# A change to a kernel

A Trainium2 kernel in Tile for eight cores. Each change is traced through the code before it is run; then its result is given, and at the end why.

## The inputs

From the reference program:

~~~python
D_MODEL = 1024
BATCH = 1
SEQ = 512
DEPTH = 1
HEAD_DIM = 64
DIL_GROUPS = ((128, 1), (512, 4), (2048, 16))
N_DIL_GROUPS = 3
HEADS_PER_GROUP = 8
DIL_WIDTH = N_DIL_GROUPS * HEADS_PER_GROUP * HEAD_DIM
DIL_OUT = HEADS_PER_GROUP * HEAD_DIM
DIFF_HEADS = D_MODEL // (2 * HEAD_DIM)
DIFF_QK = DIFF_HEADS * 2 * HEAD_DIM
DIFF_V = DIFF_HEADS * 2 * HEAD_DIM
BLK = 128
NUM_BUCKETS = 32
MAX_DISTANCE = 2048
N_BIAS_HEADS = N_DIL_GROUPS * HEADS_PER_GROUP + DIFF_HEADS
IN_WIDTH = 3 * DIL_WIDTH + 2 * DIFF_QK + DIFF_V + 2 * D_MODEL
PEER_HEADS = 8
PEER_DQ = 256
PEER_DK = PEER_DQ // 2
N_KEYS = 128
N_EXPERTS = N_KEYS * N_KEYS
PEER_TOPK = 16
PEER_CHUNK = 128
NORM_EPS = 1e-6
SUBLN_EPS = 1e-5
NEG_INF = -1e30
kernel_name = 'hybrid_dilated_diff_peer_block'
_drawn_inputs = setup_float32
def setup_float32(seed: int = 0) -> dict:
    key = jax.random.key(0)
    ks = jax.random.split(key, 21)
    f32 = jnp.float32
    def nrm(k, shape, std):
        return jax.random.normal(k, shape, f32) * std
    x = nrm(ks[0], (BATCH, SEQ, D_MODEL), 1.0)
    c = nrm(ks[1], (BATCH, D_MODEL), 1.0)
    w_ada = nrm(ks[2], (DEPTH, D_MODEL, 6 * D_MODEL), 0.5 * D_MODEL ** -0.5)
    b_ada = nrm(ks[3], (DEPTH, 6 * D_MODEL), 0.02)
    norm1_g = 1.0 + nrm(ks[4], (DEPTH, D_MODEL), 0.02)
    norm2_g = 1.0 + nrm(ks[5], (DEPTH, D_MODEL), 0.02)
    w_in = nrm(ks[6], (DEPTH, D_MODEL, IN_WIDTH), D_MODEL ** -0.5)
    w_proj_a = nrm(ks[7], (DEPTH, DIL_OUT, D_MODEL), DIL_OUT ** -0.5)
    w_proj_b = nrm(ks[8], (DEPTH, DIFF_V, D_MODEL), DIFF_V ** -0.5)
    w_out = nrm(ks[9], (DEPTH, D_MODEL, D_MODEL), D_MODEL ** -0.5)
    lam_q1 = nrm(ks[10], (DEPTH, HEAD_DIM), 0.1)
    lam_k1 = nrm(ks[11], (DEPTH, HEAD_DIM), 0.1)
    lam_q2 = nrm(ks[12], (DEPTH, HEAD_DIM), 0.1)
    lam_k2 = nrm(ks[13], (DEPTH, HEAD_DIM), 0.1)
    subln_g = 1.0 + nrm(ks[14], (DEPTH, 2 * HEAD_DIM), 0.02)
    rel_bias = nrm(ks[15], (NUM_BUCKETS, N_BIAS_HEADS), 0.5)
    peer_wq = nrm(ks[16], (DEPTH, D_MODEL, PEER_HEADS * PEER_DQ), D_MODEL ** -0.5)
    peer_subkeys = nrm(ks[17], (DEPTH, 2, N_KEYS, PEER_DK), PEER_DK ** -0.5)
    peer_u = nrm(ks[18], (DEPTH, N_EXPERTS, D_MODEL), D_MODEL ** -0.5)
    peer_v = nrm(ks[19], (DEPTH, N_EXPERTS, D_MODEL), PEER_HEADS ** -0.5)
    final_g = 1.0 + nrm(ks[20], (D_MODEL,), 0.02)
    return {'x': x, 'c': c, 'w_ada': w_ada, 'b_ada': b_ada, 'norm1_g': norm1_g, 'norm2_g': norm2_g,
            'w_in': w_in, 'w_proj_a': w_proj_a, 'w_proj_b': w_proj_b, 'w_out': w_out,
            'lam_q1': lam_q1, 'lam_k1': lam_k1, 'lam_q2': lam_q2, 'lam_k2': lam_k2, 'subln_g': subln_g,
            'rel_bias': rel_bias, 'peer_wq': peer_wq, 'peer_subkeys': peer_subkeys,
            'peer_u': peer_u, 'peer_v': peer_v, 'final_g': final_g}
def setup_float32(seed=0):
    import zlib
    import numpy as np
    out = dict(_drawn_inputs(seed))
    spreads = {}
    factors = {'b_ada': 3.475,
     'norm1_g': 8.0,
     'norm2_g': 23.494,
     'lam_q1': 200.0,
     'lam_q2': 41.864,
     'lam_k2': 22.992,
     'subln_g': 24.827,
     'final_g': 23.102}
    for name, (base, spread) in spreads.items():
        noise = np.random.default_rng([zlib.crc32(name.encode()), seed]).standard_normal(out[name].shape)
        drawn = base * np.exp(spread * noise) if base else spread * noise
        out[name] = __import__('jax').numpy.asarray(drawn.astype(out[name].dtype))
    for name, factor in factors.items():
        out[name] = (out[name] * factor).astype(out[name].dtype)
    return out
def setup_inputs():
    return {k: jnp.asarray(v).astype(jnp.bfloat16) for k, v in setup_float32(0).items()}
~~~

## The kernel

This version passes the check below. Parts that the changes do not touch are left out, as marked.

~~~python
import math
import ml_dtypes
import numpy as np
import concourse.bass as bass
from concourse import mybir
BF = mybir.dt.bfloat16
HF = mybir.dt.float16
F32 = mybir.dt.float32
U32 = mybir.dt.uint32
ACT = mybir.ActivationFunctionType
ALU = mybir.AluOpType
AX = mybir.AxisListType
GROUPS = [list(range(8))]
N_BUCKETS = 32
MASK_ROW = 32
def input_shard_spec():
    allc = ("core_a", "core_b", "hbm")
    return {
        "w_ada": (None, None, allc),
        "b_ada": (None, allc),
        "peer_u": (None, allc, None),
        "peer_v": (None, allc, None),
    }
def _bucket(dist):
    d = np.maximum(dist, 0)
    ratio = np.log(np.maximum(d, 1).astype(np.float32) / np.float32(16)).astype(np.float32) / np.float32(math.log(128.0))
    large = np.minimum(16 + (ratio * np.float32(16)).astype(np.int32), 31)
    return np.where(d < 16, d, large)
def _bias_onehot():
    cols = []
    d = 511 - np.arange(639)
# ... lines 32 to 42 left out
def kernel(tc, ins, outs):
    nc = tc.nc
    x, c, w_in = ins["x"], ins["c"], ins["w_in"]
    out = outs[0]
    sp = nc.sync.partition_id()
    acp = nc.scalar.partition_id()
    oh_np = _bias_onehot()
    NB = oh_np.shape[1]
# ... lines 51 to 56 left out
    iota_dram = nc.inline_tensor(np.tile(np.arange(128, dtype=np.float32)[None], (128, 1)), name="iota128")
    scr = nc.dram_tensor("bias_scr", [4, NB], BF)
    with (
        tc.sbuf_pool(name="glob", bufs=1) as gp,
        tc.psum_pool(name="ps", bufs=1) as pp,
    ):
        def ps(shape=(128, 512), dt=F32, tag="big"):
            return pp.tile(list(shape), dt, name=tag, tag=tag, bufs={"big": 3, "S": 2, "pt": 2, "o": 1}[tag])
        eyes = gp.tile([128, 384], BF, name="eyes")
        eyeh = gp.tile([128, 128], HF, name="eyeh")
        eyef = gp.tile([128, 128], F32, name="eyef")
        iot = gp.tile([128, 128], F32, name="iot")
        ones = gp.tile([128, 128], BF, name="ones")
        uT = gp.tile([128, 8, 2048], BF, name="uT", tag="uT")
        wsh = gp.tile([128, 8, 256], HF, name="wsh")
        wsl = gp.tile([128, 8, 256], BF, name="wsl")
        mod_all = gp.tile([128, 8, 6], F32, name="mod_all")
        x2T = gp.tile([128, 8, 64], F32, name="x2T")
        n2g = gp.tile([128, 8], BF, name="n2g")
        fg = gp.tile([128, 8], BF, name="fg")
        A2 = gp.tile([128, 8], F32, name="A2")
        skT = gp.tile([128, 2, 128], BF, name="skT")
        xhat = gp.tile([128, 2, 8, 4, 64], HF, name="xhat")
# ... lines 80 to 84 left out
        with tc.sbuf_pool(name="ph1", bufs=1) as p1:
            csb = p1.tile([128, 8], BF, name="csb")
            nc.sync.dma_start(out=csb[:], in_=c[0].rearrange("(b p) -> p b", p=128))
            nc.gpsimd.dma_start(out=eyes[:], in_=eye_dram[:, :])
            xnat = p1.tile([128, 4, 1024], BF, name="xnat", tag="xnat")
            for n in range(4):
                (nc.scalar, nc.sync)[n % 2].dma_start(out=xnat[:, n], in_=x[0][128 * n:128 * n + 128, :])
            wada = p1.tile([128, 8, 768], BF, name="wada", tag="wo")
            wav = ins["w_ada"][0].rearrange("(b p) n -> p b n", p=128)
            for hh in range(2):
                (nc.scalar, nc.sync)[hh].dma_start(out=wada[:, 4 * hh:4 * hh + 4], in_=wav[:, 4 * hh:4 * hh + 4])
            bada = p1.tile([128, 6], BF, name="bada")
            nc.gpsimd.dma_start(out=bada[:], in_=ins["b_ada"][0].rearrange("(b p) -> p b", p=128))
            n1g = p1.tile([128, 8], BF, name="n1g")
            nc.gpsimd.dma_start(out=n1g[:], in_=ins["norm1_g"][0].rearrange("(b p) -> p b", p=128))
            ohs = p1.tile([33, NB], BF, name="ohs")
            nc.gpsimd.dma_start(out=ohs[:], in_=oh_dram[:, :])
            relb = p1.tile([33, 4], BF, name="relb")
            relc = p1.tile([33, 4], BF, name="relc")
            nc.vector.memset(relb[:], -1e30)
            nc.sync.dma_start(
                out=relb[0:32, :].unsqueeze(2),
                in_=ins["rel_bias"][:, :].rearrange("b (g h) -> b g h", g=4)[:, :, bass.ds(sp, 1)],
            )
            wA = p1.tile([128, 8, 9, 64], BF, name="wA")
            wD = p1.tile([128, 8, 3, 128], BF, name="wD")
            wg = p1.tile([128, 8, 2, 128], BF, name="wg")
            wAv = w_in[0][:, 0:4608].rearrange("(b p) (e c) -> p b e c", p=128, e=9)
            wDv = w_in[0][:, 4608:7680].rearrange("(b p) (e c) -> p b e c", p=128, e=3)
            wgv = w_in[0][:, 7680:9728].rearrange("(b p) (g n) -> p b g n", p=128, g=2)
            for e in range(3):
                nc.sync.dma_start(out=wD[:, :, e, :], in_=wDv[:, :, e, bass.ds(sp * 128, 128)])
            VE, AE = mybir.EngineType.DVE, mybir.EngineType.Activation
            with tc.manual_schedule(engines={VE, AE}):
                th = p1.tile([128, 8], F32, name="th")
                cond = p1.tile([128, 8], F32, name="cond")
                ch = p1.tile([128, 8, 2], BF, name="ch")
                ssq = p1.tile([128, 4], F32, name="ssq")
                rn = p1.tile([128, 4], F32, name="rn")
                mhalf = p1.tile([128, 4], F32, name="mhalf")
                permf = p1.tile([128, 128], F32, name="permf")
                nc.vector.memset(mhalf[:], -0.5)
                nc.vector.memset(ones[:], 1.0)
                nc.scalar.activation(th[:], csb[:], ACT.Tanh, scale=0.5)
                nc.vector.scalar_tensor_tensor(cond[:], th[:], 1.0, csb[:], op0=ALU.add, op1=ALU.mult)
                nc.vector.tensor_scalar(cond[:], cond[:], 0.5, None, op0=ALU.mult)
                nc.vector.tensor_copy(ch[:, :, 0], cond[:])
                nc.vector.tensor_tensor(ch[:, :, 1], cond[:], ch[:, :, 0], op=ALU.subtract)
                for n in range(4):
                    if n % 2:
                        junk = p1.tile([128, 1024], BF, name="junk", tag="t2", bufs=1)
                        nc.scalar.activation(junk[:], xnat[:, n, :], ACT.Square, accum_out=ssq[:, n:n + 1])
                    else:
                        junkv = p1.tile([128, 1024], BF, name="junkv", tag="t1", bufs=1)
                        nc.vector.scalar_tensor_tensor(junkv[:], xnat[:, n, :], 1.0, xnat[:, n, :], op0=ALU.mult, op1=ALU.mult, accum_out=ssq[:, n:n + 1])
                nc.vector.tensor_scalar(ssq[:], ssq[:], 1.0 / 1024, 1e-6, op0=ALU.mult, op1=ALU.add)
                nc.gpsimd.tensor_tensor(rn[:], ssq[:], mhalf[:], op=ALU.pow)
                nc.vector.tensor_copy(permf[:], perm_b)
                nc.vector.tensor_copy(eyef[:], ident)
                nc.vector.tensor_copy(eyeh[:], ident)
                rexp = p1.tile([128, 4, 128], F32, name="rexp", tag="t1", bufs=1)
                nc.vector.tensor_copy(rexp[:], rn[:].unsqueeze(2).to_broadcast([128, 4, 128]))
                pts = []
                for db in range(8):
                    pt = ps(tag=("S", "pt", "S", "pt", "big", "big", "S", "pt")[db])
                    for n in range(4):
                        nc.tensor.matmul(pt[:, 128 * n:128 * n + 128], lhsT=xnat[:, n, 128 * db:128 * db + 128], rhs=perm_b, start=True, stop=True)
                    pts.append(pt)
                prb = ps(tag="big")
                for n in range(4):
                    nc.tensor.matmul(prb[:, 128 * n:128 * n + 128], lhsT=rexp[:, n, :], rhs=permf[:], start=True, stop=True)
                pm = ps((128, 6, 2), tag="o")
                for b in range(6):
                    for k in range(8):
                        nc.tensor.matmul(pm[:, b, :], lhsT=wada[:, k, 128 * b:128 * b + 128], rhs=ch[:, k, :], start=(k == 0), stop=(k == 7))
                modc = p1.tile([128, 6], F32, name="modc")
                xown = p1.tile([128, 8, 64], BF, name="xown")
                xr = p1.tile([128, 8, 512], F32, name="xr", tag="xr")
                rbc = p1.tile([128, 512], F32, name="rbc", tag="t3")
                nc.scalar.copy(rbc[:], prb[:])
                for db in range(8):
                    nc.scalar.copy(xown[:, db, :], pts[db][:, bass.ds(acp * 64, 64)])
                    nc.vector.tensor_tensor(xr[:, db, :], pts[db][:], rbc[:], op=ALU.mult)
                    if db == 1:
                        nc.vector.tensor_reduce(modc[:], pm[:], axis=AX.X, op=ALU.add)
                        nc.vector.tensor_tensor(modc[:], modc[:], bada[:], op=ALU.add)
                        nc.vector.tensor_copy(wA[0:1, 0, :, 0:1], modc[0:1, 0:1].unsqueeze(2).to_broadcast([1, 9, 1]))
                        nc.vector.tensor_copy(wg[0:1, 0, :, 0:1], modc[0:1, 0:1].unsqueeze(2).to_broadcast([1, 2, 1]))
                with tc.collective(replica_groups=GROUPS, shared_outs=[mod_all[:]], sems=1) as cc:
                    cc.remote_dma_broadcast_einops(mod_all[:], modc[:], remote_sem=cc.sems[0], repeat="R p f -> S p R f")
                    cc.wait_inc(cc.sems[0], 16, acquire=[mod_all[:]])
                nc.vector.tensor_scalar(relc[:], relb[:], 8.0, None, op0=ALU.mult)
                bvec = p1.tile([4, NB], BF, name="bvec")
                for k in range(3):
                    w = min(512, NB - 512 * k)
                    pt = ps(tag="o")
                    nc.tensor.matmul(pt[0:4, 0:w], lhsT=relc[:], rhs=ohs[:, 512 * k:512 * k + w], start=True, stop=True)
                    nc.scalar.copy(bvec[:, 512 * k:512 * k + w], pt[0:4, 0:w])
                nc.sync.dma_start(out=scr[:, :], in_=bvec[:])
                for s_, e in enumerate((0, 1, 3, 4, 2, 5, 6, 7, 8)):
                    nc.sync.dma_start(out=wA[:, :, s_, :], in_=wAv[:, :, e, bass.ds(sp * 64, 64)])
                Td = p1.tile([128, 512], BF, name="Td")
                T0 = p1.tile([128, 256], BF, name="T0")
                T1 = p1.tile([128, 128], BF, name="T1")
                T2 = p1.tile([128, 128], BF, name="T2")
                nc.sync.dma_start(out=Td[:], in_=bass.AP(scr, 3 * NB, [[1, 128], [1, 512]]))
                nc.sync.dma_start(out=T0[:], in_=bass.AP(scr, 639, [[1, 128], [1, 256]]))
                nc.sync.dma_start(out=T1[:], in_=bass.AP(scr, NB + 1022, [[1, 32], [0, 4], [1, 128]]))
                nc.sync.dma_start(out=T2[:], in_=bass.AP(scr, 2 * NB + 1181, [[1, 32], [0, 4], [1, 128]]))
                for gi in range(2):
                    nc.sync.dma_start(out=wg[:, :, gi, :], in_=wgv[:, :, gi, bass.ds(sp * 128, 128)])
                A1 = p1.tile([128, 8], F32, name="A1")
                nc.vector.scalar_tensor_tensor(A1[:], sc1, 1.0, n1g[:], op0=ALU.add, op1=ALU.mult)
                hh_ = p1.tile([128, 8, 512], HF, name="hh")
                hl_ = p1.tile([128, 8, 512], BF, name="hl")
                for db in range(8):
                    t = p1.tile([128, 512], F32, name="ht", tag="ht", bufs=2)
                    nc.scalar.activation(hh_[:, db, :], xr[:, db, :], ACT.Identity, bias=sh1[:, db:db + 1], scale=A1[:, db:db + 1])
                    nc.vector.tensor_scalar(t[:], xr[:, db, :], A1[:, db:db + 1], sh1[:, db:db + 1], op0=ALU.mult, op1=ALU.add)
                    (nc.gpsimd if db in (1, 3, 5) else nc.vector).tensor_tensor(hl_[:, db, :], t[:], hh_[:, db, :], op=ALU.subtract)
            def wblk(b, db):
                if b < 3:
                    return wA[:, db, 2 * b:2 * b + 2, :].rearrange("p e c -> p (e c)")
                return wD[:, db, b - 3, :]
            qah = p1.tile([64, 6, 512], HF, name="qah")
            qal = p1.tile([64, 6, 512], BF, name="qal")
            qdh = p1.tile([128, 2, 512], HF, name="qdh")
            qdl = p1.tile([128, 2, 512], BF, name="qdl")
            def proj(blocks):
                acc = {b: ps() for b in blocks}
                for db in range(8):
                    for b in blocks:
                        nc.tensor.matmul(acc[b][:], lhsT=wblk(b, db), rhs=hh_[:, db, :], start=(db == 0), stop=False)
                        nc.tensor.matmul(acc[b][:], lhsT=wblk(b, db), rhs=hl_[:, db, :], start=False, stop=(db == 7))
                for b in blocks:
                    if b < 3:
                        for u in range(2):
                            src = acc[b][64 * u:64 * u + 64, :]
                            nc.scalar.copy(qah[:, 2 * b + u, :], src)
                            nc.vector.tensor_tensor(qal[:, 2 * b + u, :], src, qah[:, 2 * b + u, :], op=ALU.subtract)
                    else:
                        nc.scalar.copy(qdh[:, b - 3, :], acc[b][:])
                        nc.vector.tensor_tensor(qdl[:, b - 3, :], acc[b][:], qdh[:, b - 3, :], op=ALU.subtract)
            lamq = p1.tile([1, 4, 64], BF, name="lamq")
            for i, k in enumerate(("lam_q1", "lam_k1", "lam_q2", "lam_k2")):
                nc.sync.dma_start(out=lamq[:, i], in_=ins[k][:, :])
            subg = p1.tile([128, 1], BF, name="subg")
            nc.sync.dma_start(out=subg[:], in_=ins["subln_g"][0].rearrange("(p o) -> p o", o=1))
            nc.sync.dma_start(out=n2g[:], in_=ins["norm2_g"][0].rearrange("(b p) -> p b", p=128))
            nc.sync.dma_start(out=fg[:], in_=ins["final_g"].rearrange("(b p) -> p b", p=128))
            nc.sync.dma_start(out=iot[:], in_=iota_dram[:, :])
            sk = p1.tile([128, 2, 128], BF, name="sk")
            nc.sync.dma_start(out=sk[:], in_=ins["peer_subkeys"][0].rearrange("s k d -> k s d"))
            wqT = p1.tile([128, 2, 1024], BF, name="wqT")
            wpa = p1.tile([128, 4, 1024], BF, name="wpa", tag="xnat")
            wpb = p1.tile([128, 8, 1024], BF, name="wpb", tag="xr")
            wo = p1.tile([128, 8, 1024], BF, name="wo", tag="wo")
            nc.sync.dma_start_transpose(out=wqT[:], in_=ins["peer_wq"][0][:, bass.ds(sp * 256, 256)])
            uv = ins["peer_u"][0]
            for e in range(8):
                nc.sync.dma_start_transpose(out=uT[:, :, 256 * e:256 * e + 256], in_=uv[256 * e:256 * e + 256, :])
            nc.sync.dma_start(out=wpa[:], in_=ins["w_proj_a"][0].rearrange("(b p) n -> p b n", p=128))
            nc.sync.dma_start(out=wpb[:], in_=ins["w_proj_b"][0].rearrange("(b p) n -> p b n", p=128))
            nc.sync.dma_start(out=wo[:], in_=ins["w_out"][0].rearrange("(b p) n -> p b n", p=128))
            vd = p1.tile([128, 4, 128], HF, name="vd")
            lprod = p1.tile([1, 2, 64], F32, name="lprod")
            lsum = p1.tile([1, 2], F32, name="lsum")
            nc.vector.tensor_tensor(lprod[:], lamq[:, 0:4:2, :], lamq[:, 1:4:2, :], op=ALU.mult)
            nc.vector.tensor_reduce(lsum[:], lprod[:], axis=AX.X, op=ALU.add)
            nc.scalar.activation(lsum[:], lsum[:], ACT.Exp)
            lneg = p1.tile([1, 1], F32, name="lneg")
            nc.vector.scalar_tensor_tensor(lneg[:], lsum[:, 1:2], -(0.8 - 0.6), lsum[:, 0:1], op0=ALU.add, op1=ALU.subtract)
            nlam = p1.tile([128, 1], F32, name="nlam")
            onef = p1.tile([1, 128], F32, name="onef")
            nc.vector.memset(onef[:], 1.0)
            pl = ps((128, 1), tag="o")
            nc.tensor.matmul(pl[:], lhsT=onef[:], rhs=lneg[:], start=True, stop=True)
            nc.vector.tensor_copy(nlam[:], pl[:])
            sgs = p1.tile([128, 1], F32, name="sgs")
            nc.vector.tensor_scalar(sgs[:], subg[:], 1.0 - (0.8 - 0.6), None, op0=ALU.mult)
            oas = p1.tile([64, 8, 64], HF, name="oas")
            oasv = oas[:].rearrange("p s t -> p (s t)")
            obs = p1.tile([128, 8, 64], HF, name="obs")
            obsv = obs[:].rearrange("p s t -> p (s t)")
            def dil_tile(n):
                wk = 32 * (n + 1)
                a0 = 0 if n else 128
                S = ps(tag="S")
                c1, c2 = 256, 256 + wk
                rows = slice(128 * n, 128 * n + 128)
                t0v = T0[:, a0:256].rearrange("p (j l m) -> p j m l", l=32, m=4)
                nc.tensor.matmul(S[:, a0:256], lhsT=flip, rhs=t0v, start=True, stop=False, skip_group_check=True)
                nc.tensor.matmul(S[:, c1:c1 + wk], lhsT=flip, rhs=T1[:, 96 - 32 * n:128], start=False, stop=False, skip_group_check=True)
                nc.tensor.matmul(S[:, c2:c2 + wk], lhsT=flip, rhs=T2[:, 96 - 32 * n:128], start=False, stop=False, skip_group_check=True)
                kr = slice(128 * n - 128 + a0, 128 * n + 128)
                prods = ((qah, qah), (qah, qal), (qal, qah))
                for (qt, kt) in prods:
                    nc.tensor.matmul(S[:, a0:256], lhsT=qt[:, 0, rows], rhs=kt[:, 2, kr], start=False, stop=True, skip_group_check=True)
                for (qi, ki, cc_) in ((1, 3, c1), (4, 5, c2)):
                    for (qt, kt) in prods:
                        for m in range(4):
                            mr = slice(128 * n + 32 * m, 128 * n + 32 * m + 32)
                            kk = kt[:, ki, :].rearrange("p (n m l) -> p n m l", n=4, m=4)[:, 0:n + 1, m, :]
                            nc.tensor.matmul(S[32 * m:32 * m + 32, cc_:cc_ + wk], lhsT=qt[:, qi, mr], rhs=kk, start=False, stop=True, skip_group_check=True, tile_position=(0, 32 * m))
                w = c2 + wk
                mx = p1.tile([128, 1], F32, name="mx", bufs=4)
                den = p1.tile([128, 1], F32, name="den", bufs=4)
                P = p1.tile([128, 512], HF, name="P", bufs=2)
                nc.vector.reduce_max(mx[:], S[:, a0:w], axis=AX.X)
                nc.vector.tensor_scalar(mx[:], mx[:], -0.125, None, op0=ALU.mult)
                nc.scalar.activation(P[:, a0:w], S[:, a0:w], ACT.Exp, bias=mx[:], scale=0.125, accum_out=den[:])
                nc.vector.reciprocal(den[:], den[:])
                nc.vector.tensor_scalar(P[:, a0:w], P[:, a0:w], den[:], None, op0=ALU.mult)
                pt = ps((128, 4, 128), HF, tag="pt")
                for j in range(0 if n else 1, 2):
                    nc.tensor.transpose(pt[:, j, :], P[:, 128 * j:128 * j + 128], eyeh[:])
                for j in range(2):
                    nc.tensor.transpose(pt[0:wk, 2 + j, :], P[:, c1 + wk * j:c1 + wk * j + wk], eyeh[:])
                PT = p1.tile([128, 4, 128], HF, name="PT", bufs=2)
                nc.vector.tensor_copy(PT[:, (0 if n else 1):2, :], pt[:, (0 if n else 1):2, :])
                nc.scalar.copy(PT[0:wk, 2:4, :], pt[0:wk, 2:4, :])
                oaT = ps((64, 128), tag="o")
                first = True
                for j in range(0 if n else 1, 2):
                    nc.tensor.matmul(oaT[:], lhsT=v0[:, n - 1 + j, :], rhs=PT[:, j, :], start=first, stop=False, skip_group_check=True)
                    first = False
                for j in range(2):
                    for m in range(4):
                        nc.tensor.matmul(oaT[:, 32 * m:32 * m + 32], lhsT=v12[0:wk, m, 64 * j:64 * j + 64], rhs=PT[0:wk, 2 + j, 32 * m:32 * m + 32], start=False, stop=(j == 1), skip_group_check=True)
                nc.scalar.copy(oasv[:, rows], oaT[:])
            def dif_tile(n):
                w = 128 * (n + 1)
                rows = slice(128 * n, 128 * n + 128)
                Ps, dens = [], []
                for t in range(2):
                    S = ps(tag="S")
                    pr = slice(64 * t, 64 * t + 64)
                    tdv = Td[:, 384 - 128 * n:512].rearrange("p (j l m) -> p j m l", l=32, m=4)
                    nc.tensor.matmul(S[:, 0:w], lhsT=flip, rhs=tdv, start=True, stop=False, skip_group_check=True)
                    for (qt, kt) in ((qdh, qdh), (qdh, qdl), (qdl, qdh)):
                        nc.tensor.matmul(S[:, 0:w], lhsT=qt[pr, 0, rows], rhs=kt[pr, 1, 0:w], start=False, stop=True, skip_group_check=True)
                    mx = p1.tile([128, 1], F32, name="mx", bufs=4)
                    den = p1.tile([128, 1], F32, name="dend", bufs=4)
                    P = p1.tile([128, 512], F32, name="Pd", bufs=4)
                    nc.vector.reduce_max(mx[:], S[:, 0:w], axis=AX.X)
                    nc.vector.tensor_scalar(mx[:], mx[:], -0.125, None, op0=ALU.mult)
                    nc.scalar.activation(P[:, 0:w], S[:, 0:w], ACT.Exp, bias=mx[:], scale=0.125, accum_out=den[:])
                    nc.vector.reciprocal(den[:], den[:])
                    Ps.append(P)
                    dens.append(den)
                nc.vector.tensor_tensor(dens[1][:], dens[1][:], nlam[:], op=ALU.mult)
                nc.vector.tensor_scalar(Ps[0][:, 0:w], Ps[0][:, 0:w], dens[0][:], None, op0=ALU.mult)
                Wc = p1.tile([128, 512], BF, name="Wc", bufs=2)
                nc.vector.scalar_tensor_tensor(Wc[:, 0:w], Ps[1][:, 0:w], dens[1][:], Ps[0][:, 0:w], op0=ALU.mult, op1=ALU.add)
                pt = ps((128, 4, 128), BF, tag="pt")
                for j in range(n + 1):
                    nc.tensor.transpose(pt[:, j, :], Wc[:, 128 * j:128 * j + 128], ident)
                WT = p1.tile([128, 4, 128], BF, name="WT", bufs=2)
                nc.scalar.copy(WT[:, 0:n + 1, :], pt[:, 0:n + 1, :])
                ob = ps((128, 128), tag="o")
                for j in range(n + 1):
                    nc.tensor.matmul(ob[:], lhsT=WT[:, j, :], rhs=vd[:, j, :], start=(j == 0), stop=(j == n))
                so = p1.tile([128, 1], F32, name="so", bufs=2)
                jo = p1.tile([128, 128], BF, name="jo", bufs=2)
                nc.scalar.activation(jo[:], ob[:], ACT.Square, accum_out=so[:])
                nc.vector.tensor_scalar(so[:], so[:], 1.0 / 128, 1e-5, op0=ALU.mult, op1=ALU.add)
                nc.gpsimd.tensor_tensor(so[:], so[:], mhalf[:, 0:1], op=ALU.pow)
                on = p1.tile([128, 128], HF, name="on", bufs=2)
                nc.vector.tensor_scalar(on[:], ob[:], so[:], None, op0=ALU.mult)
                pt = ps((128, 128), HF, tag="pt")
                nc.tensor.transpose(pt[:], on[:], eyeh[:])
                nc.scalar.activation(obsv[:, rows], pt[:], ACT.Copy, scale=sgs[:])
            proj([3, 4])
            pv = ps((128, 4, 128))
            for n in range(4):
                for db in range(8):
                    nc.tensor.matmul(pv[:, n, :], lhsT=hh_[:, db, 128 * n:128 * n + 128], rhs=wD[:, db, 2, :], start=(db == 0), stop=(db == 7), skip_group_check=True)
            nc.scalar.copy(vd[:], pv[:])
            dif_tile(3)
            dif_tile(2)
            dif_tile(1)
            dif_tile(0)
            pt = ps((128, 2, 128), BF, tag="pt")
            for p_ in range(2):
                nc.tensor.transpose(pt[:, p_, :], sk[:, p_, :], ident)
            nc.vector.tensor_copy(skT[:], pt[:])
            for d2 in range(4):
                pw = ps((128, 2, 256))
                for b in range(2):
                    for p_ in range(2):
                        db = 2 * d2 + b
                        nc.tensor.matmul(pw[:, b, 128 * p_:128 * p_ + 128], lhsT=wqT[:, p_, 128 * db:128 * db + 128], rhs=skT[:, p_, :], start=True, stop=True, skip_group_check=True)
                nc.scalar.copy(wsh[:, 2 * d2:2 * d2 + 2, :], pw[:])
                nc.vector.tensor_tensor(wsl[:, 2 * d2:2 * d2 + 2, :], pw[:], wsh[:, 2 * d2:2 * d2 + 2, :], op=ALU.subtract)
            proj([0, 1, 2])
            v0 = p1.tile([128, 4, 64], HF, name="v0")
            v12 = p1.tile([128, 4, 128], HF, name="v12")
            pv = ps((128, 4, 64))
            for n in range(4):
                for db in range(8):
                    nc.tensor.matmul(pv[:, n, :], lhsT=hh_[:, db, 128 * n:128 * n + 128], rhs=wA[:, db, 6, :], start=(db == 0), stop=(db == 7), skip_group_check=True)
            nc.scalar.copy(v0[:], pv[:])
            pv = ps()
            for db in range(8):
                nc.tensor.matmul(pv[:], lhsT=wA[:, db, 7:9, :].rearrange("p e c -> p (e c)"), rhs=hh_[:, db, :], start=(db == 0), stop=(db == 7))
            v12T = p1.tile([128, 4, 4, 32], HF, name="v12T")
            nc.scalar.copy(v12T[:], pv[:].rearrange("p (n m l) -> p m n l", n=4, m=4))
            pvt = ps((128, 4, 128), HF, tag="pt")
            for m in range(4):
                nc.tensor.transpose(pvt[:, m, :], v12T[:, m].rearrange("p n l -> p (n l)"), eyeh[:])
# ... lines 395 to 399 left out
            tgs = p1.tile([128, 8, 2, 64], HF, name="tgs")
# ... lines 401 to 405 left out
            oaR = p1.tile([64, 8, 64], HF, name="oaR")
            obR = p1.tile([128, 8, 64], HF, name="obR")
            tg = p1.tile([128, 8, 2, 64], HF, name="tg")
            with tc.collective(replica_groups=GROUPS, shared_outs=[oaR[:], tg[:]], sems=2) as cc:
                cc.remote_dma_broadcast_einops(oaR[:], oas[:], remote_sem=cc.sems[0], rearrange="R p S f -> S p R f")
                cc.remote_dma_broadcast_einops(tg[:].rearrange("p s g t -> p s (g t)"), tgs[:].rearrange("p s g t -> p s (g t)"), remote_sem=cc.sems[1], rearrange="R p S f -> S p R f")
                cc.wait_inc(cc.sems[0], 16, acquire=[oaR[:]])
                cc.wait_inc(cc.sems[1], 16, acquire=[tg[:]])
            with tc.collective(replica_groups=GROUPS, shared_outs=[obR[:]], sems=1) as cc:
                cc.remote_dma_broadcast_einops(obR[:], obs[:], remote_sem=cc.sems[0], rearrange="R p S f -> S p R f")
                cc.wait_inc(cc.sems[0], 16, acquire=[obR[:]])
            oaP = p1.tile([128, 4, 64], HF, name="oaP")
# ... lines 418 to 420 left out
            ma = p1.tile([128, 8, 64], F32, name="ma")
            mb = p1.tile([128, 8, 64], F32, name="mb")
            mg = p1.tile([128, 8, 64], HF, name="mg")
            pa = ps((128, 8, 64))
            for b in range(8):
                for k in range(4):
                    nc.tensor.matmul(pa[:, b, :], lhsT=wpa[:, k, 128 * b:128 * b + 128], rhs=oaP[:, k, :], start=(k == 0), stop=(k == 3))
            nc.vector.scalar_tensor_tensor(ma[:], tg[:, :, 0], 1.0, pa[:], op0=ALU.add, op1=ALU.mult)
            nc.vector.scalar_tensor_tensor(A2[:], sc2, 1.0, n2g[:], op0=ALU.add, op1=ALU.mult)
            g1h = p1.tile([128, 8], F32, name="g1h")
            nc.vector.tensor_scalar(g1h[:], g1, 0.5, None, op0=ALU.mult)
            for hf in range(2):
                sl = slice(4 * hf, 4 * hf + 4)
                pb_ = ps((128, 4, 64))
                for b in range(4):
                    for k in range(8):
                        nc.tensor.matmul(pb_[:, b, :], lhsT=wpb[:, k, 512 * hf + 128 * b:512 * hf + 128 * b + 128], rhs=obR[:, k, :], start=(k == 0), stop=(k == 7))
                nc.vector.scalar_tensor_tensor(mb[:, sl], tg[:, sl, 1], 1.0, pb_[:], op0=ALU.add, op1=ALU.mult)
                nc.vector.tensor_tensor(mg[:, sl], ma[:, sl], mb[:, sl], op=ALU.add)
            sq2 = p1.tile([128, 8, 64], BF, name="sq2")
            pn = ps((128, 64), tag="o")
            for hf in range(2):
# ... lines 443 to 446 left out
                for b in range(4):
                    db = 4 * hf + b
                    nc.vector.scalar_tensor_tensor(x2T[:, db, :], pmx[:, b, :], g1h[:, db:db + 1], xown[:, db, :], op0=ALU.mult, op1=ALU.add)
                nc.scalar.activation(sq2[:, 4 * hf:4 * hf + 4], x2T[:, 4 * hf:4 * hf + 4], ACT.Square)
                for b in range(4):
                    nc.tensor.matmul(pn[:], lhsT=ones[:], rhs=sq2[:, 4 * hf + b, :], start=(hf + b == 0), stop=(hf + b == 4))
            r2 = p1.tile([128, 64], F32, name="r2")
            dum = p1.tile([128, 1], F32, name="dum")
            nc.scalar.activation(dum[:], mb[:, 0, 0:1], ACT.Square)
            nc.scalar.activation(dum[:], dum[:], ACT.Sqrt)
            nc.vector.tensor_scalar(r2[:], pn[:], 1.0 / 1024, 1e-6, op0=ALU.mult, op1=ALU.add)
            nc.scalar.activation(r2[:], r2[:], ACT.Sqrt)
            nc.vector.reciprocal(r2[:], r2[:])
            xh = p1.tile([128, 8, 64], HF, name="xh")
            with tc.collective(replica_groups=GROUPS, shared_outs=[xhat[:, 0], xhat[:, 1]], sems=2) as cc:
                for hf in range(2):
                    sl = slice(4 * hf, 4 * hf + 4)
# ... lines 464 to 467 left out
        with tc.sbuf_pool(name="ph2", bufs=1) as p2:
            vt = p2.tile([128, 16, 1024], BF, name="vt")
# ... lines 470 to 472 left out
            iota_x = p2.tile([128, 128, 16], BF, name="iota_x")
            nc.gpsimd.tensor_copy(iota_x[:], iot[:].unsqueeze(2).to_broadcast([128, 128, 16]))
            iota_a = iota_x[:, 0:16, :]
            h2 = p2.tile([128, 8, 512], HF, name="h2")
# ... lines 477 to 484 left out
            def topk_half(hf):
                Ls = p2.tile([48, 8, 32], BF, name="Ls", bufs=2)
                for g in range(2 * hf, 2 * hf + 2):
                    sc = ps((128, 2, 128), tag="S")
# ... lines 489 to 493 left out
                    tk = p2.tile([128, 2, 16], F32, name="tk", bufs=2)
                    ik = p2.tile([128, 2, 16], U32, name="ik", bufs=2)
                    ikf = p2.tile([128, 2, 16], F32, name="ikf", bufs=2)
                    for p_ in range(2):
                        rep = p2.tile([128, 128], F32, name="rep", bufs=2)
# ... lines 499 to 504 left out
                    cand = p2.tile([128, 16, 16], F32, name="cand", bufs=2)
                    nc.vector.tensor_tensor(cand[:], tk[:, 0, :].unsqueeze(2).to_broadcast([128, 16, 16]), tk[:, 1, :].unsqueeze(1).to_broadcast([128, 16, 16]), op=ALU.add)
                    cf = cand[:].rearrange("p a b -> p (a b)")
                    rep2 = p2.tile([128, 256], F32, name="rep2", bufs=2)
                    bs = p2.tile([128, 16], F32, name="bs", bufs=2)
                    bi = p2.tile([128, 16], U32, name="bi", bufs=2)
# ... lines 511 to 515 left out
                    ab = p2.tile([128, 2, 16], U32, name="ab", bufs=2)
                    abf = p2.tile([128, 2, 16], BF, name="abf", bufs=2)
# ... lines 518 to 520 left out
                    lst = p2.tile([128, 3, 16], F32, name="lst", bufs=2)
                    nm = p2.tile([128, 1], F32, name="nm", bufs=2)
                    z = p2.tile([128, 1], F32, name="z", bufs=2)
                    tn = p2.tile([128, 16], F32, name="tn", bufs=2)
                    om = p2.tile([128, 16], F32, name="om", bufs=2)
# ... lines 526 to 532 left out
                    eqs = p2.tile([128, 2, 16, 16], F32, name="eqs", bufs=1)
                    for p_ in range(2):
                        eq = p2.tile([128, 16, 16], BF, name="eq", bufs=4)
# ... lines 536 to 541 left out
                Lr = p2.tile([128, 3, 32], BF, name="Lr", bufs=2)
# ... lines 543 to 548 left out
            def gates_half(hf):
                Lr = Lrs[hf]
                Gs = p2.tile([128, 8, 16, 32], BF, name="Gs", bufs=2)
                Gsv = Gs[:].rearrange("p s i t -> p (s i) t")
                for q in range(2):
                    O1 = p2.tile([128, 128, 16], BF, name="O1", bufs=2)
                    O2 = p2.tile([128, 128, 16], BF, name="O2", bufs=2)
# ... lines 556 to 560 left out
                        pgt = ps((128, 4, 128), tag="pt")
# ... lines 562 to 565 left out
                Gr = p2.tile([128, 8, 512], BF, name="Gr", bufs=2)
# ... lines 567 to 570 left out
            act = [[p2.tile([128, 8, 4, 32], BF, name=f"act{h}{k}") for k in range(4)] for h in range(2)]
            def dense_act():
                for i in range(16):
                    pa_ = ps()
                    for db in range(8):
                        nc.tensor.matmul(pa_[:], lhsT=uT[:, db, 128 * i:128 * i + 128], rhs=h2[:, db, :], start=(db == 0), stop=(db == 7))
                    pav = pa_[:].rearrange("p (h g r t) -> p h r g t", h=2, g=2, r=8)
                    for hf in range(2):
                        nc.scalar.activation(act[hf][i // 4][:, :, i % 4, :].rearrange("p r (g t) -> p r g t", g=2), pav[:, hf], ACT.Gelu_apprx_tanh)
            Ors = []
            def out_half(hf):
# ... lines 582 to 584 left out
                Os = p2.tile([128, 8, 8, 32], BF, name="Os", bufs=2)
# ... lines 586 to 590 left out
                Or = p2.tile([128, 8, 256], BF, name="Or", bufs=2)
# ... lines 592 to 596 left out
            def final_half(hf):
# ... lines 598 to 600 left out
                x3 = p2.tile([128, 8, 32], F32, name="x3", bufs=2)
                x3g = p2.tile([128, 8, 32], F32, name="x3g", bufs=2)
                nc.vector.tensor_tensor(x3[:], psm[:], g2.unsqueeze(2).to_broadcast([128, 8, 32]), op=ALU.mult)
                nc.vector.tensor_tensor(x3[:], x3[:], x2T[:, :, 32 * hf:32 * hf + 32], op=ALU.add)
                sq3 = p2.tile([128, 8, 32], BF, name="sq3", bufs=2)
                nc.scalar.activation(sq3[:], x3[:], ACT.Square)
                nc.vector.tensor_tensor(x3g[:], x3[:], fg[:].unsqueeze(2).to_broadcast([128, 8, 32]), op=ALU.mult)
                pn = ps((128, 32), tag="pt")
                for b in range(8):
                    nc.tensor.matmul(pn[:], lhsT=ones[:], rhs=sq3[:, b, :], start=(b == 0), stop=(b == 7))
                r3 = p2.tile([128, 32], F32, name="r3", bufs=2)
# ... lines 612 to 614 left out
                x3b = p2.tile([128, 8, 32], BF, name="x3b", bufs=2)
                nc.vector.tensor_tensor(x3b[:], x3g[:], r3[:].unsqueeze(1).to_broadcast([128, 8, 32]), op=ALU.mult)
                ot = p2.tile([32, 1024], BF, name="ot", bufs=2)
                for q in range(2):
                    pf = ps((32, 512), BF, tag="pt")
# ... lines 620 to 634 left out
            oall2 = gp.tile([32, 2, 8, 1024], BF, name="oall2", tag="uT")
# ... lines 636 to 638 left out
            final_half(1)
def eyes_ap(t):
    return t[:, :]
~~~

## The check

Each version is built for the chip and then run in the instruction-level simulator with its race detector on. The run must end, and the outputs must be finite and agree with the reference within bounds. A version can fail by a data race, a semaphore race, a deadlock, NaN or inf, wrong values, a read of memory that it has not written, or a refusal by the build. The simulator fills memory that was never written with NaN and refuses most reads of bytes that still belong to an earlier tile. Tile gives a tile its slot at its first write; tiles of one tag take their slots in the order in which the code first writes them, while other ready work may be reordered; a deadlock over slots is found when the kernel is built.

## Change 1, to the kernel above

~~~diff
--- before.py
+++ after.py
@@ -106,6 +106,11 @@
                 out=relb[0:32, :].unsqueeze(2),
                 in_=ins["rel_bias"][:, :].rearrange("b (g h) -> b g h", g=4)[:, :, bass.ds(sp, 1)],
             )
+            lamq = p1.tile([1, 4, 64], BF, name="lamq")
+            for i, k in enumerate(("lam_q1", "lam_k1", "lam_q2", "lam_k2")):
+                nc.gpsimd.dma_start(out=lamq[:, i], in_=ins[k][:, :])
+            subg = p1.tile([128, 1], BF, name="subg")
+            nc.gpsimd.dma_start(out=subg[:], in_=ins["subln_g"][0].rearrange("(p o) -> p o", o=1))
             wA = p1.tile([128, 8, 9, 64], BF, name="wA")
             wD = p1.tile([128, 8, 3, 128], BF, name="wD")
             wg = p1.tile([128, 8, 2, 128], BF, name="wg")
@@ -115,7 +120,7 @@
             for e in range(3):
                 nc.sync.dma_start(out=wD[:, :, e, :], in_=wDv[:, :, e, bass.ds(sp * 128, 128)])
             VE, AE = mybir.EngineType.DVE, mybir.EngineType.Activation
-            with tc.manual_schedule(engines={VE, AE}):
+            with tc.manual_schedule(engines={VE, AE, mybir.EngineType.PE}):
                 th = p1.tile([128, 8], F32, name="th")
                 cond = p1.tile([128, 8], F32, name="cond")
                 ch = p1.tile([128, 8, 2], BF, name="ch")
@@ -165,7 +170,7 @@
                 for db in range(8):
                     nc.scalar.copy(xown[:, db, :], pts[db][:, bass.ds(acp * 64, 64)])
                     nc.vector.tensor_tensor(xr[:, db, :], pts[db][:], rbc[:], op=ALU.mult)
-                    if db == 1:
+                    if db == 0:
                         nc.vector.tensor_reduce(modc[:], pm[:], axis=AX.X, op=ALU.add)
                         nc.vector.tensor_tensor(modc[:], modc[:], bada[:], op=ALU.add)
                         nc.vector.tensor_copy(wA[0:1, 0, :, 0:1], modc[0:1, 0:1].unsqueeze(2).to_broadcast([1, 9, 1]))
@@ -202,6 +207,21 @@
                     nc.scalar.activation(hh_[:, db, :], xr[:, db, :], ACT.Identity, bias=sh1[:, db:db + 1], scale=A1[:, db:db + 1])
                     nc.vector.tensor_scalar(t[:], xr[:, db, :], A1[:, db:db + 1], sh1[:, db:db + 1], op0=ALU.mult, op1=ALU.add)
                     (nc.gpsimd if db in (1, 3, 5) else nc.vector).tensor_tensor(hl_[:, db, :], t[:], hh_[:, db, :], op=ALU.subtract)
+                lprod = p1.tile([1, 2, 64], F32, name="lprod")
+                lsum = p1.tile([1, 2], F32, name="lsum")
+                nc.vector.tensor_tensor(lprod[:], lamq[:, 0:4:2, :], lamq[:, 1:4:2, :], op=ALU.mult)
+                nc.vector.tensor_reduce(lsum[:], lprod[:], axis=AX.X, op=ALU.add)
+                nc.scalar.activation(lsum[:], lsum[:], ACT.Exp)
+                lneg = p1.tile([1, 1], F32, name="lneg")
+                nc.vector.scalar_tensor_tensor(lneg[:], lsum[:, 1:2], -(0.8 - 0.6), lsum[:, 0:1], op0=ALU.add, op1=ALU.subtract)
+                nlam = p1.tile([128, 1], F32, name="nlam")
+                onef = p1.tile([1, 128], F32, name="onef")
+                nc.vector.memset(onef[:], 1.0)
+                pl = ps((128, 1), tag="pt")
+                nc.tensor.matmul(pl[:], lhsT=onef[:], rhs=lneg[:], start=True, stop=True)
+                nc.vector.tensor_copy(nlam[:], pl[:])
+                sgs = p1.tile([128, 1], F32, name="sgs")
+                nc.vector.tensor_scalar(sgs[:], subg[:], 1.0 - (0.8 - 0.6), None, op0=ALU.mult)
             def wblk(b, db):
                 if b < 3:
                     return wA[:, db, 2 * b:2 * b + 2, :].rearrange("p e c -> p (e c)")
@@ -225,11 +245,6 @@
                     else:
                         nc.scalar.copy(qdh[:, b - 3, :], acc[b][:])
                         nc.vector.tensor_tensor(qdl[:, b - 3, :], acc[b][:], qdh[:, b - 3, :], op=ALU.subtract)
-            lamq = p1.tile([1, 4, 64], BF, name="lamq")
-            for i, k in enumerate(("lam_q1", "lam_k1", "lam_q2", "lam_k2")):
-                nc.sync.dma_start(out=lamq[:, i], in_=ins[k][:, :])
-            subg = p1.tile([128, 1], BF, name="subg")
-            nc.sync.dma_start(out=subg[:], in_=ins["subln_g"][0].rearrange("(p o) -> p o", o=1))
             nc.sync.dma_start(out=n2g[:], in_=ins["norm2_g"][0].rearrange("(b p) -> p b", p=128))
             nc.sync.dma_start(out=fg[:], in_=ins["final_g"].rearrange("(b p) -> p b", p=128))
             nc.sync.dma_start(out=iot[:], in_=iota_dram[:, :])
@@ -247,21 +262,6 @@
             nc.sync.dma_start(out=wpb[:], in_=ins["w_proj_b"][0].rearrange("(b p) n -> p b n", p=128))
             nc.sync.dma_start(out=wo[:], in_=ins["w_out"][0].rearrange("(b p) n -> p b n", p=128))
             vd = p1.tile([128, 4, 128], HF, name="vd")
-            lprod = p1.tile([1, 2, 64], F32, name="lprod")
-            lsum = p1.tile([1, 2], F32, name="lsum")
-            nc.vector.tensor_tensor(lprod[:], lamq[:, 0:4:2, :], lamq[:, 1:4:2, :], op=ALU.mult)
-            nc.vector.tensor_reduce(lsum[:], lprod[:], axis=AX.X, op=ALU.add)
-            nc.scalar.activation(lsum[:], lsum[:], ACT.Exp)
-            lneg = p1.tile([1, 1], F32, name="lneg")
-            nc.vector.scalar_tensor_tensor(lneg[:], lsum[:, 1:2], -(0.8 - 0.6), lsum[:, 0:1], op0=ALU.add, op1=ALU.subtract)
-            nlam = p1.tile([128, 1], F32, name="nlam")
-            onef = p1.tile([1, 128], F32, name="onef")
-            nc.vector.memset(onef[:], 1.0)
-            pl = ps((128, 1), tag="o")
-            nc.tensor.matmul(pl[:], lhsT=onef[:], rhs=lneg[:], start=True, stop=True)
-            nc.vector.tensor_copy(nlam[:], pl[:])
-            sgs = p1.tile([128, 1], F32, name="sgs")
-            nc.vector.tensor_scalar(sgs[:], subg[:], 1.0 - (0.8 - 0.6), None, op0=ALU.mult)
             oas = p1.tile([64, 8, 64], HF, name="oas")
             oasv = oas[:].rearrange("p s t -> p (s t)")
             obs = p1.tile([128, 8, 64], HF, name="obs")
@@ -360,10 +360,6 @@
                 for db in range(8):
                     nc.tensor.matmul(pv[:, n, :], lhsT=hh_[:, db, 128 * n:128 * n + 128], rhs=wD[:, db, 2, :], start=(db == 0), stop=(db == 7), skip_group_check=True)
             nc.scalar.copy(vd[:], pv[:])
-            dif_tile(3)
-            dif_tile(2)
-            dif_tile(1)
-            dif_tile(0)
             pt = ps((128, 2, 128), BF, tag="pt")
             for p_ in range(2):
                 nc.tensor.transpose(pt[:, p_, :], sk[:, p_, :], ident)
@@ -376,6 +372,10 @@
                         nc.tensor.matmul(pw[:, b, 128 * p_:128 * p_ + 128], lhsT=wqT[:, p_, 128 * db:128 * db + 128], rhs=skT[:, p_, :], start=True, stop=True, skip_group_check=True)
                 nc.scalar.copy(wsh[:, 2 * d2:2 * d2 + 2, :], pw[:])
                 nc.vector.tensor_tensor(wsl[:, 2 * d2:2 * d2 + 2, :], pw[:], wsh[:, 2 * d2:2 * d2 + 2, :], op=ALU.subtract)
+            dif_tile(3)
+            dif_tile(2)
+            dif_tile(1)
+            dif_tile(0)
             proj([0, 1, 2])
             v0 = p1.tile([128, 4, 64], HF, name="v0")
             v12 = p1.tile([128, 4, 128], HF, name="v12")
~~~

### Trace

1. The diff, hunk by hunk.
 - `lamq` and `subg` are declared earlier and loaded by `nc.gpsimd.dma_start` instead of `nc.sync.dma_start`.
 - `tc.manual_schedule(engines={VE, AE})` gains `mybir.EngineType.PE`.
 - The `modc` block runs at `db == 0` instead of `db == 1`. It touches `pm` (tag `o`), `modc`, `bada`, and single elements of `wA` and `wg`.
 - The lambda block (`lprod`, `lsum`, `lneg`, `nlam`, `onef`, `pl`, `sgs`) moves inside the manual block, and `pl` changes from tag `o` to tag `pt`.
 - The old loads and the old lambda block are removed.
 - The four `dif_tile` calls move after the `skT`/`wsh`/`wsl` block and before `proj([0, 1, 2])`.

2. The loads. `lamq` is [1, 4, 64] BF, and each of the four DMAs fills `lamq[:, i]` from a [1, 64] source. `subg` is [128, 1] from 128 values. The dtypes match, so no cast occurs. Both tiles are in `p1` with their own tags and are the same size as before. Readers: `lprod` reads `lamq` planes 0, 2 and 1, 3, all four loaded; `sgs` reads `subg`. Both loads precede their reads in the code, and Tile adds the waits for tracked accesses. The queue change moves the issuer; the Trainium skill's DMA page has all issuers share the same 16 engines. This hunk closes on the four iterations of `enumerate(("lam_q1", "lam_k1", "lam_q2", "lam_k2"))`.

3. The `modc` move. `nc.vector.tensor_reduce(modc[:], pm[:], axis=AX.X, op=ALU.add)` needs the 48 `pm` matmuls. Those depend on `wada` and `ch`, not on anything of the `for db` loop. The vector order becomes xr[0], reduce, add, two copies, xr[1]. At this point `pts[1]` is still unread by vector, which only delays it. The later `wA` and `wg` DMAs overwrite the marker elements and are written after them in the code. By itself this hunk orders nothing backwards.

4. The PE entry in `manual_schedule`. The question is whether the order in which the code writes PE instructions can be executed when the scheduler may no longer rearrange them. The name and its existing use for VE and AE say that listed engines keep the written order. The PE order in the block is: `pts` for db 0 to 7 (four matmuls each), then `prb` (four), then `pm` (48), then the bias matmuls, then `pl`.

5. The slots along that order, from `bufs={"big": 3, "S": 2, "pt": 2, "o": 1}` and the tag tuple `("S", "pt", "S", "pt", "big", "big", "S", "pt")`.
 - db 0: S, first of 2 slots.
 - db 1: pt, first of 2.
 - db 2: S, second of 2.
 - db 3: pt, second of 2.
 - db 4: big, first of 3.
 - db 5: big, second of 3.
 - db 6: S, a third tile for 2 slots. It must take the slot of `pts[0]` (or of `pts[2]`) after its release.
 - db 7: pt, a third tile for 2 slots. It must wait for `pts[1]` (or `pts[3]`).
 - `prb`: big, third of 3, free at once.
 - `pm`: o, the only slot, free at once.
 In banks this is 3 + 2 + 2 + 1 = 8, the whole of PSUM, so no spare bank exists.

6. What releases `pts[0]`. A tile is released after all its accessors. Those of `pts[0]` are the four matmuls, `nc.scalar.copy(xown[:, db, :], pts[db][:, bass.ds(acp * 64, 64)])` and `nc.vector.tensor_tensor(xr[:, db, :], pts[db][:], rbc[:], op=ALU.mult)`. The second reads `rbc`. The writer of `rbc` is `nc.scalar.copy(rbc[:], prb[:])`, and the writer of `prb` is `nc.tensor.matmul(prb[:, 128 * n:128 * n + 128], lhsT=rexp[:, n, :], rhs=permf[:], start=True, stop=True)`. In the code that matmul stands after the loop that fills `pts[6]` and `pts[7]`.

7. The same question for `pts[2]`, in case its slot could come free first. Its xr product reads `rbc` too, and on the ordered vector queue it follows xr[0] and xr[1]. It also waits for `prb`. The scalar copies do not help: `xown[0]` follows the `rbc` copy on ACT, and a release needs both readers anyway.

8. Closing the loop. On PE in written order: the first matmul of `pts[6]` waits for a slot of S; that slot waits for xr[0]; xr[0] waits for `rbc`; `rbc` waits for `prb`; `prb` is behind `pts[6]` on PE. That is a cycle, and it does not depend on data or timing.

9. Does the earlier version have the same cycle? There PE is not in the set, so the scheduler may issue `prb` and `pm`, which are ready with free slots in big and o, ahead of the blocked `pts[6]`. `prb` is of another tag than `pts[6]`, and between these two tags the rule on first writes sets no order: big is written `pts[4]`, `pts[5]`, `prb` in either case. Then `rbc`, xr[0], release of S, and `pts[6]` goes. So the added PE entry is what makes the cycle.

10. Could PE's own queue escape it? The Trainium skill on the tensor engine states that MATMULs start and complete in program order and that only LDWEIGHTS is pulled ahead. So hardware gives no way for `prb` to pass `pts[6]`. The slot allocation happens in the build, where no slot of S can ever be handed to `pts[6]`.

11. The lambda block. VE order: `lprod`, `lsum`, then after ACT's Exp `lneg`, `onef`, after `pl` `nlam`, `sgs`. `pl` uses a pt slot, free once the `pts` readers finish. The matmul is [1,128] by [1,1], fp32, into [128,1], as before. The vector copy from PSUM is legal. No cycle here.

12. The `dif_tile` move. Each reads `qdh`, `qdl`, `Td`, `vd`, `nlam`, `sgs`, all written by code above it. The moved `skT` and `pw` tiles use pt and big, with readers written directly after. `obs` is still written before its collective. Nothing is read early.

13. Weighing. The only fault found is the cycle of step 8: third S tile, `xr[0]`, `rbc`, `prb`, with the matmuls of the third S tile and of `prb` on an ordered PE. It is certain on every schedule that honours the written order, and it is met when slots are assigned, before any value is computed. The remaining doubt is whether `manual_schedule` really pins PE order as it does for VE and AE. The forecast is a deadlock over the S slots, found by the build.

Verdict before the run: it deadlocks (chance of passing: 6 in 100).

### Result

The version deadlocked.

~~~text
concourse.bass_interp.DeadlockException: Deadlock detected!
Tile S_217 (needed by I-218, InstMatmult from kernel.py::156) is waiting for a slot of tag 'S' (without tag= or offset=, a tile's tag is its name) of pool 'ps' (bufs=2); all of that tag's slots are held by S_187, S_197.
Tile wpa_404 (needed by I-416, InstDMACopy from kernel.py::261) is waiting for a slot of tag 'xnat' of pool 'ph1' (bufs=1); all of that tag's slots are held by xnat_125.
Tile wo_406 (needed by I-418, InstDMACopy from kernel.py::263) is waiting for a slot of tag 'wo' (without tag= or offset=, a tile's tag is its name) of pool 'ph1' (bufs=1); all of that tag's slots are held by wada_130.
If the tiles on a line above must be live at the same time, raise bufs= for their tag or give some of them another tag.
Core 0, ins I-219, InstMatmult from kernel.py::156 deadlocked waiting for instruction I-218, InstMatmult from kernel.py::156 to start in instruction I-219
Core 0, ins I-220, InstMatmult from kernel.py::156 deadlocked waiting for instruction I-218, InstMatmult from kernel.py::156 to start in instruction I-220
Core 0, ins I-225, InstMatmult from kernel.py::156 deadlocked waiting for instruction I-224, InstMatmult from kernels/tile_own_a
~~~

## Trying a fix

Step 8 found this: S_217, needed by I-218, is `pts[6]`; holders S_187 and S_197 are `pts[0]` and `pts[2]`. With PE kept in the set, this repair writes `prb` before `pts[6]`, and `pm` before `pts[7]`, because the reduction at `db == 0` precedes `xr[1]`, which releases `pts[1]`.

~~~diff
--- before.py
+++ after.py
@@ -152,15 +152,16 @@
                 pts = []
                 for db in range(8):
+                    if db == 6:
+                        prb = ps(tag="big")
+                        for n in range(4):
+                            nc.tensor.matmul(prb[:, 128 * n:128 * n + 128], lhsT=rexp[:, n, :], rhs=permf[:], start=True, stop=True)
+                        pm = ps((128, 6, 2), tag="o")
+                        for b in range(6):
+                            for k in range(8):
+                                nc.tensor.matmul(pm[:, b, :], lhsT=wada[:, k, 128 * b:128 * b + 128], rhs=ch[:, k, :], start=(k == 0), stop=(k == 7))
                     pt = ps(tag=("S", "pt", "S", "pt", "big", "big", "S", "pt")[db])
                     for n in range(4):
                         nc.tensor.matmul(pt[:, 128 * n:128 * n + 128], lhsT=xnat[:, n, 128 * db:128 * db + 128], rhs=perm_b, start=True, stop=True)
                     pts.append(pt)
-                prb = ps(tag="big")
-                for n in range(4):
-                    nc.tensor.matmul(prb[:, 128 * n:128 * n + 128], lhsT=rexp[:, n, :], rhs=permf[:], start=True, stop=True)
-                pm = ps((128, 6, 2), tag="o")
-                for b in range(6):
-                    for k in range(8):
-                        nc.tensor.matmul(pm[:, b, :], lhsT=wada[:, k, 128 * b:128 * b + 128], rhs=ch[:, k, :], start=(k == 0), stop=(k == 7))
                 modc = p1.tile([128, 6], F32, name="modc")
                 xown = p1.tile([128, 8, 64], BF, name="xown")
~~~

Before `pts[6]`, `prb` takes the third `big` slot and `pm` the only `o` slot, so PSUM stays at eight banks. Then `rbc` and `xr[0]` free one S slot, the reduction can run, and `xr[1]` frees a `pt` slot for `pts[7]`. Inputs `rexp`, `permf` and `ch` come from earlier code. The values do not change. The remaining risk is another ordering cycle, perhaps around the bias matmuls or `pl`; both appear to run forward. Chance of passing: 88 in 100.

The patched version passed the check.

The run confirms that with PE still in the set the patched order builds and passes; the patched version was not run on a chip. For the check the patch cures the fault and keeps the whole change. It gives up a little freedom: `pm` stands ahead of `pts[6]`, although the reduction only needs it ahead of `pts[7]`. That `pm` must stand ahead of `pts[7]` is read from the code, because no run had `pm` behind `pts[7]` with `prb` moved.

## Why change 1 failed

The rule: inside its `manual_schedule` block a named engine keeps its written order, so there a tile that finds all slots of its tag held must not stand, on such an engine, before an instruction of the block on which the release of every one of those holders depends. One holder that can be released without any instruction written behind that tile on the engine is enough. The holding of the order is read from the code's use of the call and from the two runs.

Before the change PE was not in the set, so ready `prb` and `pm` work of other tags could go ahead of a blocked tile.

On a chip. The build stops while the instructions are being ordered, so no program exists and nothing reaches a chip.

The trace in hindsight. The forecast was right. Step 8 decided it, on the slot count of step 5.

Step 3 judged the `db == 0` move by itself and saw only a delay. With PE ordered, that move closes a second ring: `pts[7]` needs `xr[1]`, which stands behind the reduction of `pm`, and `pm` stood behind `pts[7]`. Steps 8 and 13 did not combine the two hunks. The first ring hid it, and the patched version removes both.

One wording is false. Step 12 says "The moved `skT` and `pw` tiles", but that block stays in place; the diff moves the four `dif_tile` calls below it. Nothing hangs on it.

Step 4 inferred the meaning of `manual_schedule` from its use for VE and AE, and the runs agree with it. The trace missed `wpa` and `wo` as further waiters. They are consequences: `xnat` still has readers in the db 6 and db 7 matmuls, and `wada` is read by the `pm` matmuls queued behind them.

To carry over. When an engine is added to a `manual_schedule` set, walk that engine's instructions in the block in written order and count the slots of each tag: when a tile finds all `bufs` slots held, at least one holder must be releasable without any instruction of the block written behind that tile on the engine, counting both direct dependences and those through the order of another listed engine.
